# A change to a kernel

A Trainium2 kernel in Tile. Each change is traced through the code before it is run; then its result is given, and at the end why.

## The inputs

From the reference program:

~~~python
D_MODEL = 1024
BATCH = 1
SEQ = 256
DEPTH = 4
HEAD_DIM = 64
ROT_DIM = HEAD_DIM // 4
ROPE_THETA = 500000.0
N_MIXERS = 3
A_HEADS = D_MODEL // HEAD_DIM
A_KV_HEADS = 4
A_WINDOW = 128
WIN_BLK = 128
B_HEADS = D_MODEL // HEAD_DIM
B_GROUPS = ((128, 1), (512, 4), (2048, 16))
C_HEADS = D_MODEL // HEAD_DIM
MOBA_BLOCK = 256
MOBA_TOPK = 3
MOBA_QCHUNK = 16
D_FF = ((8 * D_MODEL + 3 * 256 - 1) // (3 * 256)) * 256
DN_ALPHA = (2 * DEPTH) ** 0.25
DN_BETA = (8 * DEPTH) ** -0.25
LN_EPS = 1e-5
NEG = -1e30
kernel_name = "hybrid_swa_dilated_moba_deepnorm"
_drawn_inputs = setup_inputs
def setup_inputs(seed: int = 0) -> dict:
    key = jax.random.key(seed)
    ks = jax.random.split(key, 16)
    n_a = (DEPTH + 2) // 3
    n_b = (DEPTH + 1) // 3
    n_c = DEPTH // 3
    D = D_MODEL
    a_cols = (A_HEADS + 2 * A_KV_HEADS) * HEAD_DIM
    b_cols = len(B_GROUPS) * 3 * B_HEADS * HEAD_DIM
    c_cols = 3 * C_HEADS * HEAD_DIM
    nrm = lambda k, shape, fan_in, s=1.0: jax.random.normal(k, shape, jnp.float32) * (fan_in ** -0.5) * s
    return {
        "x": jax.random.normal(ks[0], (BATCH, SEQ, D), jnp.float32),
        "positions": jnp.broadcast_to(jnp.arange(SEQ, dtype=jnp.int32), (BATCH, SEQ)),
        "ln_g": 1.0 + 0.02 * jax.random.normal(ks[1], (DEPTH, 2, D), jnp.float32),
        "ln_b": 0.02 * jax.random.normal(ks[2], (DEPTH, 2, D), jnp.float32),
        "a_w_qkv": nrm(ks[3], (n_a, D, a_cols), D),
        "a_b_qkv": 0.02 * jax.random.normal(ks[4], (n_a, a_cols), jnp.float32),
        "a_sinks": 0.5 * jax.random.normal(ks[5], (n_a, A_HEADS), jnp.float32),
        "a_w_o": nrm(ks[6], (n_a, A_HEADS * HEAD_DIM, D), A_HEADS * HEAD_DIM, DN_BETA),
        "a_b_o": 0.02 * jax.random.normal(ks[7], (n_a, D), jnp.float32),
        "b_w_qkv": nrm(ks[8], (n_b, D, b_cols), D),
        "b_w_o": nrm(ks[9], (n_b, B_HEADS * HEAD_DIM, D), B_HEADS * HEAD_DIM, DN_BETA),
        "c_w_qkv": nrm(ks[10], (n_c, D, c_cols), D),
        "c_w_o": nrm(ks[11], (n_c, C_HEADS * HEAD_DIM, D), C_HEADS * HEAD_DIM, DN_BETA),
        "w_gate_up": nrm(ks[12], (DEPTH, D, 2 * D_FF), D),
        "w_down": nrm(ks[13], (DEPTH, D_FF, D), D_FF, DN_BETA),
    }
def setup_inputs(seed=0):
    import zlib
    import numpy as np
    out = dict(_drawn_inputs(seed))
    spreads = {}
    factors = {'a_b_qkv': 7.707, 'a_sinks': 8.0, 'a_b_o': 3.33}
    for name, (base, spread) in spreads.items():
        noise = np.random.default_rng([zlib.crc32(name.encode()), seed]).standard_normal(out[name].shape)
        drawn = base * np.exp(spread * noise) if base else spread * noise
        out[name] = __import__('jax').numpy.asarray(drawn.astype(out[name].dtype))
    for name, factor in factors.items():
        out[name] = (out[name] * factor).astype(out[name].dtype)
    return out
~~~

## The kernel

This version passes the check below.

~~~python
from contextlib import ExitStack
import numpy as np
import concourse.bass as bass
import concourse.tile as tile
from concourse import mybir
from concourse._compat import with_exitstack
from concourse.masks import make_identity
F32 = mybir.dt.float32
F16 = mybir.dt.float16
BF16 = mybir.dt.bfloat16
I32 = mybir.dt.int32
AF = mybir.ActivationFunctionType
OP = mybir.AluOpType
PSUM = bass.MemoryType.PSUM
P = 128
SEQ, D = 256, 1024
DEPTH = 4
NT = SEQ // P
NK = D // P
DH = 64
ROT = DH // 4
NF = 2816
NFB = NF // P
THETA = 500000.0
ALPHA = (2 * DEPTH) ** 0.25
EPS = 1e-5
NEG = -1e30
GROUPS = ((128, 1), (512, 4), (2048, 16))
WS = 256.0
QSC = DH ** -0.5
MAGIC = 12582912.0
TWO_PI = 6.283185307179586
C1, C2 = 6.28125, 0.0019350051879882812
C3 = TWO_PI - C1 - C2
@with_exitstack
def trunk(ctx, tc, a, out):
    nc = tc.nc
    pool = lambda name, bufs, **kw: ctx.enter_context(tc.tile_pool(name=name, bufs=bufs, **kw))
    const = pool("const", 1)
    raw_p = pool("raw", 3)
    w_p = pool("w", 4)
    big = pool("big", 1)
    two = pool("two", 2)
    sm = pool("sm", 4)
    acc = pool("acc", 4, space=PSUM)
    ats = pool("ats", 3, space=PSUM)
    pvp = pool("pvp", 1, space=PSUM)
    ident = const.tile([P, P], F32, name="ident")
    make_identity(nc, ident)
    masks = const.tile([P, 1920], BF16, name="masks")
    nhalf = const.tile([P, 1], F32, name="nhalf")
    nc.vector.memset(nhalf, -0.5)
    X = []
    for t in range(NT):
        xt = const.tile([P, D], F32, name=f"x{t}")
        nc.sync.dma_start(xt, a["x"][t * P:(t + 1) * P, :])
        X.append(xt)
    pos_i = const.tile([P, NT], I32, name="pos_i")
    nc.sync.dma_start(pos_i, a["positions"].rearrange("(t p) -> p t", p=P))
    inv = const.tile([P, ROT // 2], F32, name="inv")
    nc.sync.dma_start(inv, a["inv"].partition_broadcast(P))
    sinks = const.tile([P, 2, 16], F32, name="sinks")
    nc.sync.dma_start(sinks, a["a_sinks"].partition_broadcast(P))
    nc.sync.dma_start(masks, a["masks"])
    cc = const.tile([P, NT, ROT], F32, name="cc")
    ss = const.tile([P, NT, ROT], F32, name="ss")
    posf = const.tile([P, NT], F32, name="posf")
    nc.vector.tensor_copy(posf, pos_i)
    ang = const.tile([P, NT, ROT // 2], F32, name="ang")
    for t in range(NT):
        nc.vector.tensor_scalar(ang[:, t], inv, posf[:, t:t + 1], None, op0=OP.mult)
    trn = const.tile([P, NT, ROT // 2], F32, name="trn")
    nc.vector.tensor_scalar(trn, ang, 1.0 / TWO_PI, MAGIC, op0=OP.mult, op1=OP.add)
    nc.vector.tensor_scalar(trn, trn, MAGIC, None, op0=OP.subtract)
    for c in (C1, C2, C3):
        nc.vector.scalar_tensor_tensor(ang, trn, -c, ang, op0=OP.mult, op1=OP.add)
    nc.vector.tensor_scalar(ang, ang, 3.1415925, -3.1415925, op0=OP.min, op1=OP.max)
    sn = const.tile([P, 2, NT, ROT // 2], F32, name="sn")
    nc.scalar.activation(sn[:, 0], ang, AF.Sin)
    nc.scalar.activation(sn[:, 1], ang, AF.Sin, scale=0.5)
    h8 = ROT // 2
    nc.vector.tensor_copy(ss[:, :, h8:], sn[:, 0])
    nc.vector.tensor_scalar(ss[:, :, :h8], sn[:, 0], -1.0, None, op0=OP.mult)
    nc.vector.tensor_tensor(sn[:, 1], sn[:, 1], sn[:, 1], op=OP.mult)
    for j in range(2):
        nc.vector.tensor_scalar(cc[:, :, j * h8:(j + 1) * h8], sn[:, 1], -2.0, 1.0,
                                op0=OP.mult, op1=OP.add)
    ALL = slice(None)
    LAG, LF, LV = 4, 2, 3
    tok = lambda t: slice(t * P, (t + 1) * P)
    def load_w(src, n=8, piece=2048):
        hi = w_p.tile([P, 4096], F16, name="whi")
        lo = w_p.tile([P, 4096], F16, name="wlo")
        for c in range(0, n * 512, piece):
            m = min(piece, n * 512 - c)
            s = slice(c, c + m)
            r = raw_p.tile([P, 2048], F32, name="raw")
            nc.sync.dma_start(r[:, :m], src[:, s])
            nc.scalar.activation(hi[:, s], r[:, :m], AF.Copy, scale=WS)
            nc.vector.scalar_tensor_tensor(lo[:, s], r[:, :m], WS, hi[:, s],
                                           op0=OP.mult, op1=OP.subtract)
        return (hi.rearrange("p (k n) -> p k n", n=512), lo.rearrange("p (k n) -> p k n", n=512))
    def weight_list():
        for li in range(DEPTH):
            kind, j = li % 3, li // 3
            if kind == 0:
                for c in (2, 0, 1):
                    yield a["w_a"][j, c], 8
                wo_ = a["w_ao"][j]
            else:
                m, wo_ = (a["w_b"], a["w_bo"][0]) if kind == 1 else (a["w_c"], a["w_co"][0])
                for c in range(m.shape[0]):
                    yield m[c], 8
            for h in range(2):
                yield wo_[h], 8
            for c in range(NFB // 2):
                yield a["w_gu"][li, c], 8
            for h in range(2):
                for c, n in enumerate((8, 8, 6)):
                    yield a["w_dn"][li, h, :, 4096 * c:4096 * c + 512 * n], n
    weights = weight_list()
    loaded = []
    def prefetch(n=1):
        for _ in range(n):
            src = next(weights, None)
            if src is not None:
                loaded.append(load_w(*src))
    def next_w():
        prefetch()
        return loaded.pop(0)
    def mm3(ps, st, mv, start, stop):
        nc.tensor.matmul(ps, st[0], mv[0], start=start, stop=False)
        nc.tensor.matmul(ps, st[0], mv[1], start=False, stop=False)
        nc.tensor.matmul(ps, st[1], mv[0], start=False, stop=stop)
    def split(hi, lo, src, scale=None):
        nc.scalar.activation(hi, src, AF.Copy, scale=1.0 if scale is None else scale)
        if scale is None:
            nc.vector.tensor_tensor(lo, src, hi, op=OP.subtract)
        else:
            nc.vector.scalar_tensor_tensor(lo, src, scale, hi, op0=OP.mult, op1=OP.subtract)
    def sl2(pair, *idx):
        return tuple(p.__getitem__(idx) for p in pair)
    def weave(main, fill):
        nf = 0
        for i, step in enumerate(main):
            step()
            while nf < len(fill) and nf * len(main) < (i + 1) * len(fill):
                fill[nf]()
                nf += 1
        for step in fill[nf:]:
            step()
    def transpose_x(t, XT, half):
        ps = ats.tile([P, 4, P], F32, name="at")
        for j in range(4):
            k = 4 * half + j
            nc.tensor.transpose(ps[:, j], X[t][:, k * P:(k + 1) * P], ident)
        ks = slice(4 * half, 4 * half + 4)
        split(XT[0][:, ks, tok(t)], XT[1][:, ks, tok(t)], ps)
    def new_xt():
        return (big.tile([P, NK, SEQ], F16, name="xth"), big.tile([P, NK, SEQ], F16, name="xtl"))
    late, ready = [], set()
    def flush():
        while late:
            late.pop(0)()
    def proj(XT, w, t, evac):
        cell = {}
        def k_step(k):
            if k == 0:
                cell["ps"] = acc.tile([P, 512], F32, name="acc")
            mm3(cell["ps"], sl2(XT, ALL, k, tok(t)), sl2(w, ALL, k), k == 0, k == NK - 1)
            if k == LAG:
                flush()
            if k == NK - 1:
                evac(cell["ps"], t)
        return [lambda k=k: k_step(k) for k in range(NK)]
    def rope(y, t, nh):
        t1 = sm.tile([P, nh, ROT], F32, name="rope1", bufs=2)
        t2 = sm.tile([P, nh, ROT], F32, name="rope2", bufs=2)
        cb = cc[:, t:t + 1, :].to_broadcast([P, nh, ROT])
        sb0 = ss[:, t:t + 1, :h8].to_broadcast([P, nh, h8])
        sb1 = ss[:, t:t + 1, h8:].to_broadcast([P, nh, h8])
        e = nc.gpsimd
        e.tensor_tensor(t1, y[:, :, :ROT], cb, op=OP.mult)
        e.tensor_tensor(t2[:, :, :h8], y[:, :, h8:ROT], sb0, op=OP.mult)
        e.tensor_tensor(t2[:, :, h8:], y[:, :, :h8], sb1, op=OP.mult)
        e.tensor_tensor(y[:, :, :ROT], t1, t2, op=OP.add)
    def transpose_qk(y, t, dst):
        ps = ats.tile([P, 4, P], F32, name="at")
        for j in range(4):
            nc.tensor.transpose(ps[:, j], y[:, j * P:(j + 1) * P], ident)
        split(dst[0][:, :, tok(t)], dst[1][:, :, tok(t)], ps)
        ready.add((id(dst), t))
    pv = pvp.tile([P, 4, P], F32, name="pv")
    slot = [0]
    def attend(items, oT):
        st = {}
        def scores(i):
            t, pi, heads = items[i]
            nk, ng, nh = (t + 1) * P, len(heads[0][1]), len(heads)
            per, n = 512 // nk, nk * ng
            sk = heads[0][2]
            s = sm.tile([P, 768], F32, name="s", bufs=4)
            s = s[:, :nh * (n + (sk is not None))].rearrange("p (h n) -> p h n", h=nh)
            if sk is not None:
                nc.gpsimd.tensor_copy(s[:, :, n], sk)
            l = sm.tile([P, 4], F32, name="l", bufs=6)
            ps = None
            for hi, (hh, groups, _) in enumerate(heads):
                mn = sm.tile([P, 4], F32, name="mn", bufs=6)
                for g, (qT, kT, _, mk) in enumerate(groups):
                    u = hi * ng + g
                    if u % per == 0:
                        ps = ats.tile([P, 512], F32, name="at")
                    o = u % per * nk
                    mm3(ps[:, o:o + nk], sl2(qT, ALL, tok(t)), sl2(kT, ALL, slice(0, nk)), True, True)
                    init = mn[:, g - 1:g] if g else (3e38 if sk is None else sk[:, hi:hi + 1])
                    nc.vector.tensor_tensor_reduce(
                        s[:, hi, g * nk:(g + 1) * nk], ps[:, o:o + nk], mk[t], scale=-QSC, scalar=init,
                        op0=OP.add, op1=OP.min, accum_out=mn[:, g:g + 1])
                m = mn[:, ng - 1:ng]
                nc.scalar.activation(s[:, hi], s[:, hi], AF.Exp, bias=m, scale=-1.0, accum_out=l[:, hi:hi + 1])
            nc.vector.reciprocal(l[:, :nh], l[:, :nh])
            for hi in range(nh):
                nc.vector.tensor_scalar(s[:, hi, :n], s[:, hi, :n], l[:, hi:hi + 1], None, op0=OP.mult)
            st[i] = s
        def flip(i):
            t, pi, heads = items[i]
            nb = len(heads) * len(heads[0][1]) * (t + 1)
            s, parts = st[i], []
            nq = nb // len(heads)
            for b0 in range(0, nb, 4):
                bn = min(4, nb - b0)
                ps = ats.tile([P, 4, P], F32, name="at")
                for b in range(bn):
                    nc.tensor.transpose(ps[:, b], s[:, (b0 + b) // nq, tok((b0 + b) % nq)], ident)
                ph = sm.tile([P, 4, P], F16, name="ph")
                pl = sm.tile([P, 4, P], F16, name="pl")
                split(ph[:, :bn], pl[:, :bn], ps[:, :bn])
                parts += [(ph[:, b], pl[:, b]) for b in range(bn)]
            st[i] = parts
        def values(i):
            t, pi, heads = items[i]
            parts = st.pop(i)
            for hh, groups, _ in heads:
                o = pv[hh * DH:(hh + 1) * DH, slot[0]]
                nb = len(groups) * (t + 1)
                for b in range(nb):
                    g, kt = divmod(b, t + 1)
                    mm3(o, sl2(groups[g][2], ALL, kt), parts.pop(0), b == 0, b == nb - 1)
                if hh == 1:
                    split(oT[0][:, pi, tok(t)], oT[1][:, pi, tok(t)], pv[:, slot[0]])
                    slot[0] = (slot[0] + 1) % 4
        steps = []
        for i in range(len(items) + LV):
            for fn, lag in ((scores, 0), (flip, LF), (values, LV)):
                if 0 <= i - lag < len(items):
                    steps.append(lambda fn=fn, j=i - lag: fn(j))
        return steps
    def halves(tq, pr, hh):
        return sl2(tq, slice(hh * DH, (hh + 1) * DH), pr)
    def mask_tiles(off):
        return [masks[:, off:off + P], masks[:, off + P:off + 3 * P]]
    MA, MC = mask_tiles(0), mask_tiles(384)
    MB = [mask_tiles(768 + 384 * g) for g in range(3)]
    def layer_norm(idx, folded=False):
        gb = two.tile([P, 2, D], F32, name="gb", bufs=1)
        nc.sync.dma_start(gb[:, 0], a["ln_g"][idx].partition_broadcast(P))
        nc.sync.dma_start(gb[:, 1], a["ln_b"][idx].partition_broadcast(P))
        XT = new_xt()
        def one(t, PS):
            y = X[t]
            st = sm.tile([P, 2, 6], F32, name="st")
            for h in range(2):
                s = slice(512 * h, 512 * h + 512)
                nc.vector.scalar_tensor_tensor(y[:, s], X[t][:, s], 1.0 if folded else ALPHA * WS,
                                               PS[h, t], op0=OP.mult, op1=OP.add)
                nc.vector.bn_stats(st[:, h], y[:, s])
            mv = sm.tile([P, 4], F32, name="mv")
            nc.vector.bn_aggr(mv[:, 0:2], st.rearrange("p a b -> p (a b)"))
            nc.vector.tensor_scalar(mv[:, 2:3], mv[:, 1:2], EPS * WS * WS, None, op0=OP.add)
            nc.gpsimd.tensor_tensor(mv[:, 3:4], mv[:, 2:3], nhalf, op=OP.pow)
            for h in range(2):
                s = slice(512 * h, 512 * h + 512)
                nc.vector.scalar_tensor_tensor(y[:, s], y[:, s], mv[:, 0:1], gb[:, 0, s],
                                               op0=OP.subtract, op1=OP.mult)
                nc.vector.scalar_tensor_tensor(y[:, s], y[:, s], mv[:, 3:4], gb[:, 1, s],
                                               op0=OP.mult, op1=OP.add)
                if idx < 2 * DEPTH - 1:
                    transpose_x(t, XT, h)
                else:
                    nc.sync.dma_start(out[tok(t), s], y[:, s])
        return XT, one
    def new_ps():
        return {}
    def out_steps(PS, lhs, nk, w, h, t, ks, k0=0):
        def step(k):
            if (h, t) not in PS:
                PS[h, t] = acc.tile([P, 512], F32, name="acc")
            mm3(PS[h, t], sl2(lhs, ALL, k, tok(t)), sl2(w, ALL, k - k0), k == 0, k == nk - 1)
        return [lambda k=k: step(k) for k in ks]
    def run(steps):
        for f in steps:
            f()
    def ffn(li, XT):
        hT = tuple(big.tile([P, NFB, SEQ], F16, name=n) for n in ("hth", "htl"))
        def swiglu(ps, fs, ts):
            g, u = ps[:, :, 0], ps[:, :, 1]
            n = (ts.stop - ts.start)
            th = sm.tile([P, fs.stop - fs.start, n], F32, name="th", bufs=2)
            hf = sm.tile([P, fs.stop - fs.start, n], F32, name="hf", bufs=2)
            nc.scalar.activation(th, g, AF.Tanh, scale=0.5 / WS)
            nc.vector.scalar_tensor_tensor(th, th, 1.0, g, op0=OP.add, op1=OP.mult)
            nc.vector.scalar_tensor_tensor(hf, th, 0.5 / (WS * WS), u, op0=OP.mult, op1=OP.mult)
            split(hT[0][:, fs, ts], hT[1][:, fs, ts], hf)
        def block(w, c, js, ts):
            n = ts.stop - ts.start
            ps = acc.tile([P, len(js), 2, n], F32, name="acc")
            for ji, j in enumerate(js):
                for u in range(2):
                    cs = slice((2 * j + u) * P, (2 * j + u + 1) * P)
                    for k in range(NK):
                        mm3(ps[:, ji, u], sl2(w, ALL, k, cs), sl2(XT, ALL, k, ts), k == 0, k == NK - 1)
            swiglu(ps, slice(2 * c + js[0], 2 * c + js[-1] + 1), ts)
        early = [next_w(), next_w()]
        for t in range(NT):
            for c in range(2):
                block(early[c], c, (0, 1), tok(t))
        for c in range(2, NFB // 2):
            w = next_w()
            for j in range(2):
                block(w, c, (j,), slice(0, SEQ))
        PS = new_ps()
        for c in range(3):
            w = next_w()
            for k in range((8, 8, 6)[c]):
                for t in range(NT):
                    run(out_steps(PS, hT, NFB, w, 0, t, [8 * c + k], 8 * c))
        w = next_w()
        for k in range(8):
            for t in range(NT):
                run(out_steps(PS, hT, NFB, w, 1, t, [k]))
        ws = [next_w(), next_w()]
        XT, ln = layer_norm(2 * li + 1)
        for t in range(NT):
            run(out_steps(PS, hT, NFB, ws[0], 1, t, range(8, 16), 8))
            run(out_steps(PS, hT, NFB, ws[1], 1, t, range(16, 22), 16))
            ln(t, PS)
        return XT
    def hbuf(name):
        return big.tile([P, NFB, SEQ], F16, name=name).rearrange("p f s -> p (f s)").bitcast(F32)
    def finish(li, oT, items, kA, folded=False):
        w = [next_w(), next_w()]
        PS = new_ps()
        XT, ln = layer_norm(2 * li, folded)
        o = lambda t, ks: [f for k in ks for h in range(2) for f in out_steps(PS, oT, NK, w[h], h, t, [k])]
        i0 = [it for it in items if it[0] == 0]
        i1 = [it for it in items if it[0] == 1]
        f0 = o(0, range(kA))
        weave(attend(i0, oT), f0[:LAG] + [flush] + f0[LAG:])
        rest0 = o(0, range(kA, NK))
        weave(attend(i1, oT), rest0 + [lambda: ln(0, PS)] + o(1, range(kA)))
        run(o(1, range(kA, NK)))
        ln(1, PS)
        return XT
    def mixer_a(li, j, XT):
        bias = hbuf("hth")[:, :1536]
        nc.sync.dma_start(bias, a["a_b_qkv"][j].partition_broadcast(P))
        bo = hbuf("htl")[:, :D]
        nc.sync.dma_start(bo, a["a_b_o"][j].partition_broadcast(P))
        nsink = sm.tile([P, 16], F32, name="nsink", bufs=1)
        nc.vector.tensor_scalar(nsink, sinks[:, j], -1.0, None, op0=OP.mult)
        kT = (two.tile([P, 4, SEQ], F16, name="qkh1"), two.tile([P, 4, SEQ], F16, name="qkl1"))
        vv = (big.tile([P, NT, 4, DH], F16, name="avh"), big.tile([P, NT, 4, DH], F16, name="avl"))
        qTs = [(two.tile([P, 4, SEQ], F16, name="qkh0"), two.tile([P, 4, SEQ], F16, name="qkl0"))
               for _ in range(2)]
        def evac(c):
            def fn(ps, t):
                y = two.tile([P, 512], F32, name="qkv", bufs=3)
                nc.vector.scalar_tensor_tensor(y, ps, 1.0 / WS, bias[:, 512 * c:512 * c + 512],
                                               op0=OP.mult, op1=OP.add)
                yh = y.rearrange("p (h d) -> p h d", d=DH)
                if c < 2:
                    rope(yh, t, 8)
                    late.append(lambda: transpose_qk(y, t, qTs[c]))
                    return
                split(vv[0][:, t], vv[1][:, t], yh[:, 4:8])
                rope(yh[:, 0:4], t, 4)
                kd = two.tile([P, 512], F32, name="qkv", bufs=3)
                for r in range(2):
                    nc.scalar.activation(kd.rearrange("p (g r d) -> p g r d", g=4, r=2)[:, :, r], yh[:, 0:4],
                                         AF.Copy)
                late.append(lambda: transpose_qk(kd, t, kT))
            return fn
        def items(c):
            out = []
            for t in range(NT):
                for pr in range(4):
                    heads = []
                    for hh in range(2):
                        h = 8 * c + 2 * pr + hh
                        g = h // 4
                        heads.append((hh, [(halves(qTs[c], pr, hh), halves(kT, g, hh),
                                            sl2(vv, ALL, ALL, g), MA)],
                                      nsink[:, h - hh:h - hh + 2]))
                    out.append((t, 4 * c + pr, heads))
            return out
        oT = new_ot()
        wk, w0 = next_w(), next_w()
        for t in range(NT):
            run(proj(XT, wk, t, evac(2)))
            run(proj(XT, w0, t, evac(0)))
        w1 = next_w()
        weave(attend(items(0), oT), proj(XT, w1, 0, evac(1)) + proj(XT, w1, 1, evac(1)))
        nc.vector.tensor_scalar(bo, bo, WS, None, op0=OP.mult)
        for t in range(NT):
            nc.vector.scalar_tensor_tensor(X[t], X[t], ALPHA * WS, bo, op0=OP.mult, op1=OP.add)
        return finish(li, oT, items(1), 4, True)
    def new_ot():
        return (big.tile([P, NK, SEQ], F16, name="oth"), big.tile([P, NK, SEQ], F16, name="otl"))
    def mixer_bc(li, XT, ng, mks):
        oT = new_ot()
        vs, qks, vbufs = {}, {}, []
        vb = [big.tile([P, NFB, SEQ], F16, name=n)[:, :20].rearrange("p (b f) s -> p b (f s)", b=5)
              for n in ("hth", "htl")]
        def evac_qk(g, quad):
            qk = (two.tile([P, 4, SEQ], F16, name=f"qkh{g}"), two.tile([P, 4, SEQ], F16, name=f"qkl{g}"))
            qks[g, quad] = qk
            def fn(ps, t):
                y = two.tile([P, 512], F32, name="qkv", bufs=3)
                nc.scalar.activation(y, ps, AF.Copy, scale=1.0 / WS)
                rope(y.rearrange("p (h d) -> p h d", d=DH), t, 8)
                late.append(lambda: transpose_qk(y, t, qk))
            return fn
        def evac_v(slots):
            v = tuple(b[:, len(vbufs) % 5].rearrange("p (t h d) -> p t h d", t=NT, h=8) for b in vb)
            vbufs.append(v)
            for s, key in enumerate(slots):
                vs[key] = (v, 4 * s)
            def fn(ps, t):
                split(v[0][:, t].rearrange("p h d -> p (h d)"), v[1][:, t].rearrange("p h d -> p (h d)"),
                      ps, scale=1.0 / WS)
            return fn
        def chunks(quad):
            out = [evac_qk(g, quad) for g in range(ng)]
            if ng == 3:
                out.append(evac_v([(0, quad), (1, quad)]))
            if quad % 2 == 0:
                out.append(evac_v([(ng - 1, quad), (ng - 1, quad + 1)]))
            return out
        def qkv_steps(quad):
            steps = []
            for ev in chunks(quad):
                cell = []
                def step(i, ev=ev, cell=cell):
                    if i == 0:
                        cell.append(next_w())
                        cell.extend(proj(XT, cell[0], 0, ev) + proj(XT, cell[0], 1, ev))
                    cell[1 + i]()
                steps += [lambda i=i, s=step: s(i) for i in range(2 * NK)]
            return steps
        def items(quad):
            out = []
            for t in range(NT):
                for pr in range(2):
                    heads = []
                    for hh in range(2):
                        gl = []
                        for g in range(ng):
                            v, off = vs[g, quad]
                            qk = qks[g, quad]
                            gl.append((halves(qk, pr, hh), halves(qk, 2 + pr, hh),
                                       sl2(v, ALL, ALL, off + 2 * pr + hh), mks[g]))
                        heads.append((hh, gl, None))
                    for hs in ([heads] if ng == 1 else [heads[:1], heads[1:]]):
                        out.append((t, 2 * quad + pr, hs))
            return out
        first = chunks(0)
        w = [next_w(), next_w()]
        for t in range(NT):
            for c in range(2):
                run(proj(XT, w[c], t, first[c]))
        for ev in first[2:]:
            wc = next_w()
            for t in range(NT):
                run(proj(XT, wc, t, ev))
        if ng == 1:
            run(qkv_steps(1))
            weave(attend(items(0), oT), qkv_steps(2))
            weave(attend(items(1) + items(2), oT), qkv_steps(3))
        else:
            for quad in range(3):
                weave(attend(items(quad), oT), qkv_steps(quad + 1))
        return finish(li, oT, items(3), 6)
    XT = new_xt()
    for t in range(NT):
        for h in range(2):
            transpose_x(t, XT, h)
    for li in range(DEPTH):
        kind, j = li % 3, li // 3
        if kind == 0:
            XT = mixer_a(li, j, XT)
        elif kind == 1:
            XT = mixer_bc(li, XT, 3, MB)
        else:
            XT = mixer_bc(li, XT, 1, [MC])
        XT = ffn(li, XT)
def _chunks(w, cols):
    w = w[:, cols].reshape(NK, P, -1, 512)
    return np.ascontiguousarray(w.transpose(2, 1, 0, 3)).reshape(-1, P, 4096)
def _rows(w):
    k = w.shape[0] // P
    return np.ascontiguousarray(w.reshape(k, P, 2, 512).transpose(2, 1, 0, 3)).reshape(2, P, k * 512)
def _masks():
    i, j = np.arange(P)[:, None], np.arange(P)[None, :]
    def tiles(fn):
        one = np.where(fn(i - j), 0.0, NEG)
        prev = np.where(fn(i - j + P), 0.0, NEG)
        return [one, prev, one]
    ms = tiles(lambda d: (d >= 0) & (d <= 127)) + tiles(lambda d: d >= 0)
    for win, dil in GROUPS:
        ms += tiles(lambda d: (d >= 0) & (d <= win) & (d % dil == 0))
    import ml_dtypes
    return np.concatenate(ms, axis=1).astype(ml_dtypes.bfloat16)
def _lay(i):
    A = np.arange
    qkv = lambda t, quad, base=0: base + t * 1024 + quad * 256 + A(256)
    bcols = []
    for q in range(4):
        for g in range(3):
            bcols += [qkv(0, q, g * 3072), qkv(1, q, g * 3072)]
        bcols += [qkv(2, q, 0), qkv(2, q, 3072)]
        if q % 2 == 0:
            bcols += [qkv(2, q, 6144), qkv(2, q + 1, 6144)]
    ccols = []
    for q in range(4):
        ccols += [qkv(0, q), qkv(1, q)]
        if q % 2 == 0:
            ccols += [qkv(2, q), qkv(2, q + 1)]
    gu = []
    for f in range(NFB):
        gu += [f * P + A(P), NF + f * P + A(P)]
    cat = np.concatenate
    w = {
        "x": np.asarray(i["x"])[0],
        "positions": np.asarray(i["positions"])[0],
        "ln_g": np.asarray(i["ln_g"]).reshape(2 * DEPTH, D),
        "ln_b": np.asarray(i["ln_b"]).reshape(2 * DEPTH, D),
        "a_b_qkv": np.asarray(i["a_b_qkv"]), "a_sinks": np.asarray(i["a_sinks"]), "a_b_o": np.asarray(i["a_b_o"]),
        "w_a": np.stack([_chunks(np.asarray(m), A(1536)) for m in i["a_w_qkv"]]),
        "w_ao": np.stack([_rows(np.asarray(m)) for m in i["a_w_o"]]),
        "w_b": _chunks(np.asarray(i["b_w_qkv"])[0], cat(bcols)),
        "w_bo": np.stack([_rows(np.asarray(m)) for m in i["b_w_o"]]),
        "w_c": _chunks(np.asarray(i["c_w_qkv"])[0], cat(ccols)),
        "w_co": np.stack([_rows(np.asarray(m)) for m in i["c_w_o"]]),
        "w_gu": np.stack([_chunks(np.asarray(m), cat(gu)) for m in i["w_gate_up"]]),
        "w_dn": np.stack([_rows(np.asarray(m)) for m in i["w_down"]]),
        "masks": _masks(),
        "inv": (np.float32(THETA) ** (-np.arange(0, ROT, 2, dtype=np.float32) / np.float32(ROT))).astype(np.float32),
    }
    return {k: np.ascontiguousarray(v) for k, v in w.items()}
def kernel(**inputs):
    import concourse.bacc as _bacc
    from concourse.bass_utils import run_bass_kernel_spmd as _run
    nc = _bacc.Bacc("TRN2", target_bir_lowering=False, num_devices=1)
    arrays, aps = {}, {}
    for name, v in _lay(inputs).items():
        arrays[f"in_{name}"] = v
        aps[name] = nc.dram_tensor(f"in_{name}", v.shape, mybir.dt.from_np(v.dtype), kind="ExternalInput").ap()
    out = nc.dram_tensor("out_0", (SEQ, D), F32, kind="ExternalOutput").ap()
    with tile.TileContext(nc) as tc:
        trunk(tc, aps, out)
    r = _run(nc, [arrays], core_ids=[0])
    return r.results[0]["out_0"].reshape(1, SEQ, D)
~~~

## The check

Each version is built for the chip and then run in the instruction-level simulator with its race detector on. The run must end, and the outputs must be finite and agree with the reference within bounds. A version can fail by a data race, a semaphore race, a deadlock, NaN or inf, wrong values, a read of memory that it has not written, or a refusal by the build. The simulator fills memory that was never written with NaN and refuses most reads of bytes that still belong to an earlier tile. Tile gives a tile its slot at its first write; tiles of one tag take their slots in the order in which the code first writes them, while other ready work may be reordered; a deadlock over slots is found when the kernel is built.

## Change 1, to the kernel above

~~~diff
--- before.py
+++ after.py
@@ -86,7 +86,7 @@
         nc.vector.tensor_scalar(cc[:, :, j * h8:(j + 1) * h8], sn[:, 1], -2.0, 1.0,
                                 op0=OP.mult, op1=OP.add)
     ALL = slice(None)
-    LAG, LF, LV = 4, 2, 3
+    LAG, LF, LV, LO = 4, 2, 4, 5
     tok = lambda t: slice(t * P, (t + 1) * P)
     def load_w(src, n=8, piece=2048):
         hi = w_p.tile([P, 4096], F16, name="whi")
@@ -190,44 +190,53 @@
             nc.tensor.transpose(ps[:, j], y[:, j * P:(j + 1) * P], ident)
         split(dst[0][:, :, tok(t)], dst[1][:, :, tok(t)], ps)
         ready.add((id(dst), t))
-    pv = pvp.tile([P, 4, P], F32, name="pv")
-    slot = [0]
+    pv = pvp.tile([P, 2, 4, DH], F32, name="pv")
+    turn = [0]
     def attend(items, oT):
-        st = {}
+        st, quads = {}, {}
+        def quad(i):
+            t, heads = items[i]
+            return quads.setdefault((t, heads[0][0] // 4), {})
         def scores(i):
-            t, pi, heads = items[i]
+            t, heads = items[i]
+            if t:
+                flush()
             nk, ng, nh = (t + 1) * P, len(heads[0][1]), len(heads)
             per, n = 512 // nk, nk * ng
-            sk = heads[0][2]
+            sk, mk = heads[0][2], MASK[heads[0][3]][t]
+            q = quad(i)
+            if "l" not in q:
+                q["l"] = sm.tile([P, 4], F32, name="l", bufs=6)
             s = sm.tile([P, 768], F32, name="s", bufs=4)
             s = s[:, :nh * (n + (sk is not None))].rearrange("p (h n) -> p h n", h=nh)
             if sk is not None:
                 nc.gpsimd.tensor_copy(s[:, :, n], sk)
-            l = sm.tile([P, 4], F32, name="l", bufs=6)
+            mn = sm.tile([P, 4], F32, name="mn", bufs=6)
             ps = None
-            for hi, (hh, groups, _) in enumerate(heads):
-                mn = sm.tile([P, 4], F32, name="mn", bufs=6)
-                for g, (qT, kT, _, mk) in enumerate(groups):
+            for hi, (h, groups, _, _) in enumerate(heads):
+                m = None
+                for g, (qT, kT, _) in enumerate(groups):
                     u = hi * ng + g
                     if u % per == 0:
                         ps = ats.tile([P, 512], F32, name="at")
                     o = u % per * nk
                     mm3(ps[:, o:o + nk], sl2(qT, ALL, tok(t)), sl2(kT, ALL, slice(0, nk)), True, True)
-                    init = mn[:, g - 1:g] if g else (3e38 if sk is None else sk[:, hi:hi + 1])
-                    nc.vector.tensor_tensor_reduce(
-                        s[:, hi, g * nk:(g + 1) * nk], ps[:, o:o + nk], mk[t], scale=-QSC, scalar=init,
-                        op0=OP.add, op1=OP.min, accum_out=mn[:, g:g + 1])
-                m = mn[:, ng - 1:ng]
-                nc.scalar.activation(s[:, hi], s[:, hi], AF.Exp, bias=m, scale=-1.0, accum_out=l[:, hi:hi + 1])
-            nc.vector.reciprocal(l[:, :nh], l[:, :nh])
-            for hi in range(nh):
-                nc.vector.tensor_scalar(s[:, hi, :n], s[:, hi, :n], l[:, hi:hi + 1], None, op0=OP.mult)
+                    if u % per == per - 1 or g == ng - 1:
+                        g0 = max(0, g - u % per)
+                        c0, c1 = g0 * nk, (g + 1) * nk
+                        init = (3e38 if sk is None else sk[:, hi:hi + 1]) if m is None else m
+                        m = mn[:, 2 * hi + (g0 > 0):2 * hi + (g0 > 0) + 1]
+                        nc.vector.tensor_tensor_reduce(
+                            s[:, hi, c0:c1], ps[:, o + nk - (c1 - c0):o + nk], mk[:, c0:c1], scale=-QSC,
+                            scalar=init, op0=OP.add, op1=OP.min, accum_out=m)
+                nc.scalar.activation(s[:, hi], s[:, hi], AF.Exp, bias=m, scale=-1.0,
+                                     accum_out=q["l"][:, h % 4:h % 4 + 1])
             st[i] = s
         def flip(i):
-            t, pi, heads = items[i]
-            nb = len(heads) * len(heads[0][1]) * (t + 1)
+            t, heads = items[i]
+            nq = len(heads[0][1]) * (t + 1)
+            nb = len(heads) * nq
             s, parts = st[i], []
-            nq = nb // len(heads)
             for b0 in range(0, nb, 4):
                 bn = min(4, nb - b0)
                 ps = ats.tile([P, 4, P], F32, name="at")
@@ -239,29 +248,40 @@
                 parts += [(ph[:, b], pl[:, b]) for b in range(bn)]
             st[i] = parts
         def values(i):
-            t, pi, heads = items[i]
-            parts = st.pop(i)
-            for hh, groups, _ in heads:
-                o = pv[hh * DH:(hh + 1) * DH, slot[0]]
+            t, heads = items[i]
+            q, parts = quad(i), st.pop(i)
+            if "o" not in q:
+                q["o"] = pv[:, turn[0]]
+                turn[0] = 1 - turn[0]
+            for h, groups, _, _ in heads:
                 nb = len(groups) * (t + 1)
                 for b in range(nb):
                     g, kt = divmod(b, t + 1)
-                    mm3(o, sl2(groups[g][2], ALL, kt), parts.pop(0), b == 0, b == nb - 1)
-                if hh == 1:
-                    split(oT[0][:, pi, tok(t)], oT[1][:, pi, tok(t)], pv[:, slot[0]])
-                    slot[0] = (slot[0] + 1) % 4
+                    mm3(q["o"][:, h % 4], parts.pop(0), sl2(groups[g][2], ALL, kt), b == 0, b == nb - 1)
+            if h % 4 == 3:
+                nc.vector.reciprocal(q["l"], q["l"])
+                q["y"] = sm.tile([P, 4, DH], F32, name="oy", bufs=2)
+                nc.vector.tensor_tensor(q["y"], q["o"], q["l"].unsqueeze(2).to_broadcast([P, 4, DH]), op=OP.mult)
+        def collect(i):
+            t, heads = items[i]
+            h, q = heads[-1][0], quad(i)
+            if h % 4 != 3:
+                return
+            ps = ats.tile([P, 2, P], F32, name="at")
+            y = q["y"].rearrange("p h d -> p (h d)")
+            for j in range(2):
+                nc.tensor.transpose(ps[:, j], y[:, tok(j)], ident)
+            pr = slice(h // 4 * 2, h // 4 * 2 + 2)
+            split(oT[0][:, pr, tok(t)], oT[1][:, pr, tok(t)], ps)
         steps = []
-        for i in range(len(items) + LV):
-            for fn, lag in ((scores, 0), (flip, LF), (values, LV)):
+        for i in range(len(items) + LO):
+            for fn, lag in ((scores, 0), (flip, LF), (values, LV), (collect, LO)):
                 if 0 <= i - lag < len(items):
                     steps.append(lambda fn=fn, j=i - lag: fn(j))
         return steps
     def halves(tq, pr, hh):
         return sl2(tq, slice(hh * DH, (hh + 1) * DH), pr)
-    def mask_tiles(off):
-        return [masks[:, off:off + P], masks[:, off + P:off + 3 * P]]
-    MA, MC = mask_tiles(0), mask_tiles(384)
-    MB = [mask_tiles(768 + 384 * g) for g in range(3)]
+    MASK = [[masks[:, o:o + n * P], masks[:, o + n * P:o + 3 * n * P]] for o, n in ((0, 1), (384, 1), (768, 3))]
     def layer_norm(idx, folded=False):
         gb = two.tile([P, 2, D], F32, name="gb", bufs=1)
         nc.sync.dma_start(gb[:, 0], a["ln_g"][idx].partition_broadcast(P))
@@ -399,10 +419,9 @@
                     for hh in range(2):
                         h = 8 * c + 2 * pr + hh
                         g = h // 4
-                        heads.append((hh, [(halves(qTs[c], pr, hh), halves(kT, g, hh),
-                                            sl2(vv, ALL, ALL, g), MA)],
-                                      nsink[:, h - hh:h - hh + 2]))
-                    out.append((t, 4 * c + pr, heads))
+                        heads.append((h, [(halves(qTs[c], pr, hh), halves(kT, g, hh), sl2(vv, ALL, ALL, g))],
+                                      nsink[:, h - hh:h - hh + 2], 0))
+                    out.append((t, heads))
             return out
         oT = new_ot()
         wk, w0 = next_w(), next_w()
@@ -417,7 +436,7 @@
         return finish(li, oT, items(1), 4, True)
     def new_ot():
         return (big.tile([P, NK, SEQ], F16, name="oth"), big.tile([P, NK, SEQ], F16, name="otl"))
-    def mixer_bc(li, XT, ng, mks):
+    def mixer_bc(li, XT, ng):
         oT = new_ot()
         vs, qks, vbufs = {}, {}, []
         vb = [big.tile([P, NFB, SEQ], F16, name=n)[:, :20].rearrange("p (b f) s -> p b (f s)", b=5)
@@ -469,10 +488,10 @@
                             v, off = vs[g, quad]
                             qk = qks[g, quad]
                             gl.append((halves(qk, pr, hh), halves(qk, 2 + pr, hh),
-                                       sl2(v, ALL, ALL, off + 2 * pr + hh), mks[g]))
-                        heads.append((hh, gl, None))
+                                       sl2(v, ALL, ALL, off + 2 * pr + hh)))
+                        heads.append((4 * quad + 2 * pr + hh, gl, None, 1 if ng == 1 else 2))
                     for hs in ([heads] if ng == 1 else [heads[:1], heads[1:]]):
-                        out.append((t, 2 * quad + pr, hs))
+                        out.append((t, hs))
             return out
         first = chunks(0)
         w = [next_w(), next_w()]
@@ -500,9 +519,9 @@
         if kind == 0:
             XT = mixer_a(li, j, XT)
         elif kind == 1:
-            XT = mixer_bc(li, XT, 3, MB)
+            XT = mixer_bc(li, XT, 3)
         else:
-            XT = mixer_bc(li, XT, 1, [MC])
+            XT = mixer_bc(li, XT, 1)
         XT = ffn(li, XT)
 def _chunks(w, cols):
     w = w[:, cols].reshape(NK, P, -1, 512)
@@ -517,8 +536,8 @@
         prev = np.where(fn(i - j + P), 0.0, NEG)
         return [one, prev, one]
     ms = tiles(lambda d: (d >= 0) & (d <= 127)) + tiles(lambda d: d >= 0)
-    for win, dil in GROUPS:
-        ms += tiles(lambda d: (d >= 0) & (d <= win) & (d % dil == 0))
+    bm = [tiles(lambda d: (d >= 0) & (d <= win) & (d % dil == 0)) for win, dil in GROUPS]
+    ms += [m[0] for m in bm] + [x for m in bm for x in m[1:]]
     import ml_dtypes
     return np.concatenate(ms, axis=1).astype(ml_dtypes.bfloat16)
 def _lay(i):
~~~

### Trace

1. Hunks in order.
- Constants: `LV` 3→4, and `LO = 5` is added.
- PSUM `pv` becomes `[P, 2, 4, DH]`, with `turn` in place of `slot`.
- `scores`: `if t: flush()`, one `l` tile per quad, one `mn` tile per item, and reductions merged over groups.
- `flip`: only `nq` is recomputed.
- `values`: operands swapped, normalisation moved to the end, new tag `oy` (bufs 2).
- `collect`: tag `at`, writes `oT`.
- `MASK` and the host `_masks` are reordered. Item tuples and the `mixer_bc` signature change.

2. Masks. Host columns are A at 0..383 and C at 384..767, then `m[0]` of three groups at 768..1151, then (prev, one) for each group at 1152..1919. That is 15·128 = 1920, the tile width. For `(768, 3)` the views are 768:1152 and 1152:1920. Group g at t=1 starts at 256g inside the second view. The lambda using `win, dil` is called inside its own comprehension pass, so no late binding occurs.

3. Does the merged reduction cover the right columns?
- B, t=0: nk=128, per=4. It fires at g=2 with g0=0, columns 0:384 and `ps[:, 0:384]`.
- B, t=1: nk=256, per=2. At u=1 it takes 0:512 of s and ps, with init 3e38 into mn[0]. At u=2 there is a new ps, g0=2, columns 512:768, ps 0:256, init mn[0], output mn[1].
- A/C, hi=1, t=0: o=128, g0=max(0,-1)=0, ps 128:256, columns 0:128, output mn[2]. `m` is reset for each head.

Every s column is written before Exp.

4. Denominator. `accum_out=q["l"][:, h % 4:h % 4 + 1]` writes four columns across 2 items (A, C) or 4 items (B). `if h % 4 == 3` reads all four after `values` of the last item, whose scores ran four iterations before. In-flight quads stay at or below about 4 against bufs 6. The exponentials are at most 1 because `m` is the minimum, the sink included, so the fp16 split holds them.

5. Values. Stationary is ph `[keys, 128 q]` and moving is V `[keys, 64]`, so out is `[q, 64]`. `pv` is 2·4·64·4 = 2048 B, one bank. Can a `start` destroy a sibling head's sum? The Trainium skill (PSUM) says it clears written bits over the bank, not data. Each head's chain finishes inside its own loop before the next starts, so only closed sums lose bits. TensorE against the VectorE read shares one tile and bank, which is dependency-tracked. The multiply has one PSUM input and one SBUF input.

6. Layout. `y[:, tok(j)]` holds heads 2j and 2j+1, so the transpose puts them on partitions 0–63 and 64–127. Pairs `h // 4 * 2` onward equal the old `pi`: h=15 gives 6:8, the old 4·1+2 and 4·1+3. `oy` is written at lag 4 and read at lag 5, so two slots suffice.

7. Is `oT` written before its readers? In `finish`, `f0` uses k<kA, which earlier attends wrote. `rest0` uses k≥kA for t=0, after `attend(i0)` has run all its steps, lag 5 included. `weave` exhausts `main`.

8. Is Q/K for t=1 ready? In mixer A the main list is now 32 steps, and `scores(4)` is index 6 after only three fill steps, so the fill's `k == LAG` flush has not run. The line `if t: flush()` issues `transpose_qk(y, 1, qTs[0])` first. That closes it. At t=0 only the first half is read.

9. Does that flush make a slot cycle? Mixer C, `attend(items(0))` with `qkv_steps(2)`: main 16, fill 32. `scores(3)` is index 4, after eight fills, so `late` holds quad 2's t=0 transpose. Its split writes a third `qkh0` tile while quads 0 and 1 hold both slots, and `scores(3)` itself still reads quad 0. The split waits, holding one `at` slot. `scores(3)` needs one `at` slot of the other two, and an `s` slot that `flip` frees. Its matmuls do not depend on the split, and the transpose ahead of them on TensorE does not wait for it either. The reads finish, the slot frees, no cycle.

In `items(1) + items(2)` the quad 3 transpose is flushed at `scores(7)`, long after quad 1's last scores.

10. `ph`/`pl` have 4 slots. B at t=1 has nb=6, so two tiles per item. At iteration 8, items 4 and 5 hold four tiles, and `flip(6)` wants two more before `values(4)` is written in code. Cycle? `flip(6)` transposes into two `at` slots of three, and its splits wait. `values(4)` needs only item 4's tiles, V, and the `pv` read of iteration 7, whose `oy` slot is free. It takes no `at` tile, so it can run and release both slots. A flush between takes the third `at`, which is still not a need of `values(4)`. It costs overlap but makes no circle.

11. Space in bytes per partition.
- const: 512+3840+8192+768 = 13312
- raw: 24576
- w: 65536
- big: 8192+22528+8192+2048 = 40960
- two: 24576+6144+8192 = 38912
- sm: rope 2048, s 12288, ph/pl 8192, th/hf 4096, oy 2048, small tags with 32 B padding 832 = 29504

The sum is 212800. The Trainium skill (SBUF) gives about 208 KiB usable, 212992. It fits by at most 192 B, which is thin if anything unseen is reserved. PSUM is 4+3+1 = 8 banks.

12. Weighing. No index, mask, ordering or accumulation fault was found. The riskiest new accesses are the `ph` writes of `flip(6)`, closed by `values(4)` needing nothing from them, and the `qkh0` write flushed ahead of `scores(3)`, closed likewise. The residual risk is a build refusal over space or slots. The forecast is a pass.

Verdict before the run: it passes the check (chance of passing: 72 in 100).

### Result

The version passed the check.

## Why change 1 passed

A near version read memory that it had not written, or went out of bounds:

~~~text
RuntimeError: Attempt to read data for sbuf tensor qkh0_164 (id: 29) accessed memory that's uninitialized
~~~

From that version to this one:

~~~diff
--- before.py
+++ after.py
@@ -87,5 +87,5 @@
                                 op0=OP.mult, op1=OP.add)
     ALL = slice(None)
-    LAG, LF, LV, LO = 4, 2, 3, 4
+    LAG, LF, LV, LO = 4, 2, 4, 5
     tok = lambda t: slice(t * P, (t + 1) * P)
     def load_w(src, n=8, piece=2048):
@@ -200,4 +200,6 @@
         def scores(i):
             t, heads = items[i]
+            if t:
+                flush()
             nk, ng, nh = (t + 1) * P, len(heads[0][1]), len(heads)
             per, n = 512 // nk, nk * ng
~~~

The easiest break is reading Q for the second token tile before its delayed transpose is written. `evac` only queues that work with `late.append(lambda: transpose_qk(y, t, qTs[c]))`, and code order decides whether the read follows the write.

In mixer A, `attend(items(0), oT)` starts with the t=1 transpose of `qTs[0]` still queued. The older kernel has 24 main steps and 16 fills. Its `scores(4)` is index 7, after five fills, so `k == LAG` had already called `flush()`. That ratio alone protected it.

Adding `collect` makes 32 main steps. In the near version, with `LV, LO` at 3 and 4, `scores(4)` is again index 7 but only four fills (k 0 to 3) precede it. The queue is not flushed, and the matmul reads the unwritten half of a `qkh0` tile. The message names `qkh0_164` as uninitialized. That this is mixer A's tile is likely, since the message names no layer.

The new lags do not help: `scores(4)` becomes index 6, after three fills. `if t:` / `flush()` places the write before every t=1 read, whatever the ratio. The deciding rule comes from the code and the message: a read placed before its write has nothing to wait for.

The trace in hindsight. The forecast was right. Step 8 decided it: 32 main steps, `scores(4)` at index 6 after three fills, no `k == LAG` flush yet, and `if t: flush()` as the closing line. The near version's message confirms that this hazard is real. The final step nevertheless ranked the `ph` and `qkh0` writes as riskiest and left out the access from step 8.

The recount of step 11 also gives 212800 bytes and 8 banks. The pass settles for the build that the thin margin suffices and that steps 9 and 10 form no slot deadlock; it does not settle chip behaviour (not run).

To carry over. When a change adds steps to the main list of a ratio-based interleave, recount how many fill steps precede each read whose producer is still queued until the fill flushes it, and find the line that forces the queued write first.
